# A change to a kernel

A Trainium2 kernel in raw Bass. Each change is traced through the code before it is run; then its result is given, and at the end why.

## The inputs

From the reference program:

~~~python
D_MODEL = 1024
BATCH = 1
SEQ = 256
DEPTH = 2
CHUNK = 64
EPS = 1e-6
POOL_WINDOWS = (2, 4, 8, 16)
POOL_GROUP = D_MODEL // 4
POOL_WIDTH = 4 * POOL_GROUP
SGU_LEN = 128
SGU_HEAD_DIM = 128
SGU_WIDTH = D_MODEL
SGU_HEADS = SGU_WIDTH // SGU_HEAD_DIM
GLA_HEADS = 4
GLA_KW = D_MODEL // 2
GLA_VW = D_MODEL
GLA_DK = GLA_KW // GLA_HEADS
GLA_DV = GLA_VW // GLA_HEADS
GLA_RANK = 16
GLA_TAU = 16.0
SB_HEAD_DIM = 128
SB_WIDTH = D_MODEL
SB_HEADS = SB_WIDTH // SB_HEAD_DIM
SB_QBLOCK = 128
EVEN_SIZES = (POOL_WIDTH, SGU_WIDTH, SGU_WIDTH, POOL_WIDTH + SGU_WIDTH)
ODD_SIZES = (GLA_KW, GLA_KW, GLA_VW, GLA_RANK, SB_WIDTH, SB_WIDTH, SB_WIDTH, GLA_VW + SB_WIDTH)
EVEN_IN = sum(EVEN_SIZES)
ODD_IN = sum(ODD_SIZES)
EVEN_MIX = POOL_WIDTH + SGU_WIDTH
ODD_MIX = GLA_VW + SB_WIDTH
N_EVEN = (DEPTH + 1) // 2
N_ODD = DEPTH // 2
DEPTH_2 = 1
HEAD_DIM = 64
ATTN_GROUPS = ((128, 1), (512, 4), (2048, 16))
N_GROUPS = len(ATTN_GROUPS)
ATTN_HEADS_PER_GROUP = 4
Q_BLOCK = 128
def setup_inputs(seed=0):
    out = dict(first_inputs(seed))
    for name, value in second_inputs(seed + 1).items():
        if name != "x":
            out[name + "_2"] = value
    return out
def setup_inputs(seed=0):
    import zlib
    import numpy as np
    out = dict(_drawn_inputs(seed))
    spreads = {}
    factors = {'pool_scale': 3.112,
     'sgu_norm_g': 7.547,
     'gla_gate_b': 7.145,
     'gla_norm_g': 6.054,
     'rwkv_k_k_2': 40.212,
     'rwkv_k_a_2': 3.747,
     'rwkv_ln_w_2': 4.226,
     'rwkv_ln_b_2': 4.034,
     'mix_post_norm_2': 4.131,
     'ffn_pre_norm_2': 12.21,
     'ffn_post_norm_2': 20.811,
     'ple_post_norm_2': 25.306}
    for name, (base, spread) in spreads.items():
        noise = np.random.default_rng([zlib.crc32(name.encode()), seed]).standard_normal(out[name].shape)
        drawn = base * np.exp(spread * noise) if base else spread * noise
        out[name] = __import__('jax').numpy.asarray(drawn.astype(out[name].dtype))
    for name, factor in factors.items():
        out[name] = (out[name] * factor).astype(out[name].dtype)
    return out
~~~

## The kernel

This version passes the check below. Parts that the changes do not touch are left out, as marked.

~~~python
from contextlib import ExitStack
import numpy as np
import concourse.bass as bass
from concourse import mybir
from concourse.alu_op_type import AluOpType as ALU
ACT = mybir.ActivationFunctionType
AX = mybir.AxisListType
F32 = mybir.dt.float32
F32R = mybir.dt.float32r
U32 = mybir.dt.uint32
P = 128
T = 256
D = 1024
KD = D // P
UNIT = 2048
CB = 256
RAW = 3
SPL = 3
NBANK = 4
EPS = 1e-6
WINDOWS = (2, 4, 8, 16)
PAD = max(WINDOWS)
ADA_PE = (1, 3, 5)
ADA_DVE = [n for n in range(24) if n not in ADA_PE]
GLA_H, GLA_C, GLA_TAU = 4, 64, 16.0
SB_H = 8
AT_G, AT_H, HD = 3, 4, 64
AT_W = AT_H * HD
AT_SPANS = ((128, 1), (512, 4), (2048, 16))
RW_H, RW_C = 8, 128
# ... lines 31 to 33 left out
def constants():
    p = np.arange(P)
    row, col = p[:, None], p[None, :]
    t = np.arange(T)
    f = lambda a: np.ascontiguousarray(a, np.float32)
# ... lines 39 to 44 stand in the diff
        "from_here": f(row >= col),
        "gla_mask": f(np.tile((row <= col) & (row // GLA_C == col // GLA_C), (1, 2))),
        "gla_run": f(np.tile(t % GLA_C != 0, (P, 1))),
        "rw_run": f(np.tile(t % RW_C != 0, (P, 1))),
        "sb_mask": f(np.concatenate([row < col, np.ones((P, P)), row < col], 1)),
# ... lines 50 to 68 left out
    return out
def layout(sizes):
    at, places = 0, {}
    for name, n in sizes:
# ... lines 73 to 79 stand in the diff
CONST_PLACES = [layout([(k, constants()[k].shape[1]) for k in ph]) for ph in PHASES]
CONST_AT = [sum(c[1] for c in CONST_PLACES[:i]) for i in range(5)]
ROWS_A, NROWS_A = layout([("ada_b", 48), ("norm_g", 16), ("pool_scale", 8), ("sgu_norm_g", 8), ("gla_gate_b", 4),
                          ("gla_norm_g", 8), ("final_g", 8)])
ROWS_B, NROWS_B = layout([("mix_pre_norm_2", 8), ("rwkv_mu_2", 14), ("rwkv_w0_2", 4), ("rwkv_a0_2", 4),
                          ("rwkv_k_k_2", 4), ("rwkv_k_a_2", 4), ("rwkv_r_k_2", 4), ("rwkv_ln_w_2", 4),
                          ("rwkv_ln_b_2", 4), ("mix_post_norm_2", 8), ("ffn_pre_norm_2", 8),
                          ("ffn_post_norm_2", 8), ("ple_post_norm_2", 8)])
WORK, SPARE = 58, 100
S_ = dict(sq=0, h=8, r=34, k=38, v=42, xx=56, zr=16, zk=21, zv=26, zx=31, lora=52,
# ... lines 90 to 97 stand in the diff
          rs=SPARE + 30, glr=SPARE + 31, st=SPARE + 16, att=SPARE + 22)
def program(nc, ins, consts, out):
    x_in = ins["x"].rearrange("a (n p) d -> p (a n) d", p=P)
    out_t = out.rearrange("a (n p) d -> p (a n) d", p=P)
    units, jobs, schedule, ada_count = [], {}, [], [0]
    def unit(w, k0, nk, c0, nc_, ada=None):
        units.append(dict(src=w[k0 * P:(k0 + nk) * P, c0:c0 + nc_].rearrange("(k p) n -> p k n", p=P),
                          nk=nk, n=nc_, ada=ada, order=len(units), index=sum(u["ada"] is None for u in units)))
        return len(units) - 1
    def job(name, kind, i, layout_, unit_list, nk, x0, ready, col=0, k0=0, blocks=(P, P), x_of=None):
        steps = [(u, k0 + k, x_of[n * nk + k] if x_of else x0 + n * nk + k) for n, u in enumerate(unit_list) for k in range(nk)]
        jobs[name, i] = dict(order=len(jobs), kind=kind, i=i, layout=layout_, steps=steps, ready=ready, col=col,
                             blocks=blocks, name=name)
        schedule.append(("job", (name, i)))
    def early(name, i):
        assert schedule[-1] == ("job", (name, i))
        schedule[-1] = ("project", (name, i))
    def finish(name, i):
        schedule.append(("evacuate", (name, i)))
    def proj(name, kind, w, c0, n, x0, ready, layout_="F", kparts=1):
        for i in range(n):
            us = [unit(w, KD * kp, KD, c0 + i * CB, CB) for kp in range(kparts)]
            job(name, kind, i, layout_, us, KD, x0, ready)
    def step(name, i=None):
        schedule.append(("step", (name, i)))
# ... lines 123 to 129 left out
    def even(name, kind, w, c0, layout_="F"):
# ... lines 131 to 162 left out
        us = [unit(ins["even_out_w"][0], KD * kp, KD, i * CB, CB) for kp in (1, 0)]
        job("eo", "residual", i, "F", us, KD, None, lambda xc: ("y_lo", 1 + (xc - 16) // 2 if xc >= 16 else 5 + (xc - 8) // 2),
            x_of=[16 + k for k in range(KD)] + [8 + k for k in range(KD)])
    def odd(name, kind, c0, i, layout_="F", n=CB, blocks=(P, P)):
# ... lines 167 to 185 left out
    order = [("sk", "copy", 3088, 0), ("sv", "copy_t", 4112, 0)]
    for i in range(1, 4):
        order += [("sq", "copy", 2064, i), ("sk", "copy", 3088, i), ("sv", "copy_t", 4112, i)]
    for n, (name, kind, c0, i) in enumerate(order):
# ... lines 190 to 203 left out
    def second(name, kind, c0, i, layout_="F", n=CB, blocks=(P, P)):
# ... lines 205 to 290 left out
    for i in range(0, 4, 2):
        us = unit(ins["w_rwkv_up_2"][0], 0, 4, i * CB, 2 * CB)
        for k in range(2):
            job("ru", "up", i + k, "F", [us], 4, 8, lambda xc: ("mixed_lo", 1), col=k * CB)
        if i == 0:
# ... lines 296 to 321 stand in the diff
    for j in jobs.values():
        for u in sorted({u for u, _, _ in j["steps"]}):
            visits += 1
            units[u]["visited"] = visits
        j["projected"] = visits
    ctx = ExitStack()
    with ctx:
# ... lines 329 to 331 left out
        def S(name):
            if name not in sems:
                sems[name] = ctx.enter_context(nc.semaphore(name))
            return sems[name]
        raw = sb("raw", [P, RAW, UNIT])
        w_hi = sb("w_hi", [P, SPL, UNIT], F32R)
        w_lo = sb("w_lo", [P, SPL, UNIT], F32R)
# ... lines 339 to 346 left out
        small = sb("small", [P, 64])
        rstd = sb("rstd", [P, T])
        s0 = sb("s0", [P, 4, HD])
        work = sb("work", [P, WORK, T])
        h_hi = sb("h_hi", [P, KD, T], F32R)
        h_lo = sb("h_lo", [P, KD, T], F32R)
        with nc.sbuf_tensor("spare", [P, 32, T], F32) as spare:
            pass
        y_hi = sb("y_hi", [P, 16, T], F32R)
        y_lo = sb("y_lo", [P, 16, T], F32R)
        PJ = [ctx.enter_context(nc.psum_tensor(f"pj{i}", [P, 512], F32)) for i in range(NBANK)]
        M = [ctx.enter_context(nc.psum_tensor(f"m{i}", [P, 512], F32)) for i in range(4)]
        def ar(c, n=1):
            return work[:, c:c + n, :] if c < SPARE else spare[:, c - SPARE:c - SPARE + n, :]
        def flat(c, n):
            return ar(c, n).rearrange("p c t -> p (c t)")
        def K(name):
            for ph, (places, _) in enumerate(CONST_PLACES):
                if name in places:
                    a, n = places[name]
                    return (cst, flat(E_["inv"], 4), cst_phase, cst_phase)[ph][:, a:a + n]
            raise KeyError(name)
        def vec(name, i=0, n=1):
            places, half = (ROWS_A, 0) if name in ROWS_A else (ROWS_B, 1)
            return cols[:, half, places[name][0] + i:places[name][0] + i + n]
# ... lines 372 to 374 left out
        def operand(part, xc):
            h, y = ((h_hi, y_hi), (h_lo, y_lo))[part]
            return h[:, xc, :] if xc < KD else y[:, xc - KD, :]
        def evacuated(eng, key):
            n = jobs[key]["order"]
            eng.wait_ge(S(f"evacuated{n % NBANK}"), n // NBANK + 1)
        def projected(eng, key):
            eng.wait_ge(S("projected"), jobs[key]["projected"])
        def split_done(eng, i):
            eng.wait_ge(S(f"split{i % SPL}"), i // SPL + 1)
        def bank_of(key):
            return PJ[jobs[key]["order"] % NBANK]
# ... lines 387 to 410 left out
        s0_flat = s0[:, :, :].rearrange("p b d -> p (b d)")
# ... lines 412 to 420 left out
        small_zero = small[:, 40:41]
        eps_col = small[:, 41:42]
# ... lines 423 to 429 left out
        lora = flat(S_["lora"], 4).rearrange("p (w n) -> p w n", w=2)
        vt = flat(S_["vt"], 4).rearrange("p (c n) -> p c n", c=2)
        bt, kbt = flat(S_["bt"], 2), flat(S_["kbt"], 2)
# ... lines 433 to 438 stand in the diff
            return flat(at, 5 if n == 4 else 3)[:, 0:n * (T + 1)].rearrange("p (b t) -> p b t", b=n)
        def rset(s):
            c = S_["sets"] + 16 * s
# ... lines 442 to 451 left out
        def sc(n):
            return flat(S_["sc"] + 3 * (n % 2), 3)[:, 0:(n % 2 + 1) * 384]
        def pt(n):
# ... lines 455 to 457 left out
        def normed_at(n):
            return ar((E_["h"], O_["h"], S_["h"], S_["h"], S_["h"])[n], 8)
# ... lines 460 to 468 left out
        def run(steps, job_part, split_to, ada_part=None):
# ... lines 470 to 537 left out
            def link(ins_):
                count[0] += 1
                ins_.then_inc(S(name), 1)
                eng.wait_ge(S(name), count[0])
# ... lines 542 to 554 left out
        def _(act):
# ... lines 556 to 573 left out
            def squares(n, src, sq, wait):
                for q in range(4):
                    wait(act, q)
                    nc.scalar.activation(ar(sq + 2 * q, 2), src[:, 2 * q:2 * q + 2, :], ACT.Square).then_inc(S("squares"), 1)
                link(nc.scalar.activation(small[:, 44:45], eps_col, ACT.Sqrt))
                act.wait_ge(S("sum_sq"), n + 1)
                nc.scalar.activation(rstd[:, :], M[0][:, 0:T], ACT.Sqrt, bias=eps_col, scale=1.0 / D).then_inc(S("rstd"), 1)
            def upper(n):
                for k in range(KD):
                    act.wait_ge(S("normed"), 8 * n + k + 1)
                    nc.scalar.activation(h_hi[:, k, :], normed_at(n)[:, k, :], ACT.Copy).then_inc(S("operand_hi"), 1)
# ... lines 585 to 708 left out
            def turn_bk():
                for c in range(2):
                    act.wait_ge(S("bk_turned"), c + 1)
                    nc.scalar.activation((bt, kbt)[c], M[2 + c][:, :], ACT.Copy).then_inc(S("bkt"), 1)
            def solve_w(c):
                act.wait_ge(S("rw_w0"), c + 1)
                link(nc.scalar.activation(w0_all[:, 0:T], M[0][:, 0:T], ACT.Copy))
                nc.scalar.activation(w0_all[:, T:2 * T], M[1][:, 0:T], ACT.Copy).then_inc(S("w0"), 1)
            def solve_u(c):
                act.wait_ge(S("rw_u0"), c + 1)
                nc.scalar.activation(u_all, M[2][:, :], ACT.Copy).then_inc(S("u0"), 1)
            def solve_y(c):
                act.wait_ge(S("rw_y"), c + 1)
                act.wait_ge(S("roped"), 6)
                nc.scalar.activation(y_f[:, :, c * P:(c + 1) * P], M[3][:, :].rearrange("p (b t) -> p b t", b=4), ACT.Copy).then_inc(S("yr"), 1)
            def gn_var():
                act.wait_ge(S("gn_c"), 1)
                nc.scalar.activation(flat(S_["gsum"], 4), flat(S_["y"], 4), ACT.Square).then_inc(S("gn_sq"), 1)
                act.wait_ge(S("gn_ss"), 1)
                for q in range(2):
                    nc.scalar.activation(flat(S_["grs2"] + 2 * q, 2), M[q + 2][:, :], ACT.Ln, bias=gn_eps_col, scale=1.0 / HD).then_inc(S("gn_ln"), 1)
                act.wait_ge(S("gn_ln"), 2)
                nc.scalar.activation(flat(S_["grs2"], 4), flat(S_["grs2"], 4), ACT.Exp, scale=-0.5).then_inc(S("gn_rs"), 1)
            def gn_mean():
                nc.scalar.activation(xx[0:96, 1, :], xx[0:96, 1, :], ACT.Sigmoid).then_inc(S("gate_x"), 1)
            def at_s(n):
                act.wait_ge(S("at_max"), n + 1)
                nc.scalar.activation(sc(n), sc(n), ACT.Exp, bias=small[:, 20 + n:21 + n], accum_out=small[:, 28 + n:29 + n]).then_inc(S("at_exp"), 1)
            def at_t(n):
                act.wait_ge(S("at_turned"), n + 1)
                if n % 2 == 0:
                    nc.scalar.activation(pt(n)[:, 0:384], M[2][:, 0:384], ACT.Copy).then_inc(S("at_pt"), 2)
                else:
                    nc.scalar.activation(pt(n)[:, 0:512], M[2][:, :], ACT.Copy).then_inc(S("at_pt"), 1)
                    nc.scalar.activation(pt(n)[:, 512:768], M[3][:, 0:T], ACT.Copy).then_inc(S("at_pt"), 1)
            def at_o(n):
                h, i = n // 2, n % 2
                half = slice(HD * (h % 2), HD * (h % 2 + 1))
                act.wait_ge(S("at_o"), n + 1)
# ... lines 748 to 778 stand in the diff
                kind = j["kind"]
                if kind in ("copy", "copy_t", "copy16"):
                    projected(act, key)
                    if kind == "copy":
                        if key[0] == "ea":
                            act.wait_ge(S("pad_zero"), 3)
                            to = a_pad[:, 2 * i:2 * i + 2, PAD:]
                        else:
                            to = ar(dest[key[0]] + 2 * i, 2)
                        fr = b[:, :].rearrange("p (c t) -> p c t", c=2)
                    elif kind == "copy_t":
                        to = flat(dest[key[0]], 6 if key[0] == "av" else 8).rearrange("p (n d) -> p n d", n=2)[:, :, i * CB:(i + 1) * CB]
                        fr = b[:, :].rearrange("p (c t) -> p c t", c=2)
                    else:
                        to, fr = flat(O_["glr"], 1)[0:16, :], b[0:16, 0:T]
                    done_reading(nc.scalar.activation(to, fr, ACT.Copy), key)
                two = b[:, :].rearrange("p (c t) -> p c t", c=2)
# ... lines 796 to 804 left out
                if kind == "rope":
# ... lines 806 to 810 left out
                    for g in range(4):
                        to_ = slice(32 * g, 32 * g + 32)
                        fr_ = slice(32 * (g ^ 1), 32 * (g ^ 1) + 32)
                        nc.scalar.activation(sw_[to_, :], b[fr_, :], ACT.Copy).then_inc(S("swapped"), 1)
                if kind == "sigmoid":
# ... lines 816 to 818 left out
                    c = S_["gate"] + (0 if key[0] == "wga" else 8) + 2 * i
                    done_reading(nc.scalar.activation(ar(c, 2), two, ACT.Sigmoid), key)
                if kind == "up" and key[0] == "au":
                    act.wait_ge(S("merged"), i + 1)
# ... lines 823 to 837 stand in the diff
                    if g >= 2:
                        act.wait_ge(S("y_f"), g - 1)
                    done_reading(nc.scalar.activation(gate_tmp("sg", g), two, ACT.Silu if kind == "gate" else ACT.Relu), key)
                    act.wait_ge(S("y_f"), g + 1)
                    c = gate_mix[key[0]](i)[1] if kind == "gate" else 2 * (i % 8)
                    if key == ("fi", 8):
                        projected(act, ("fo0", 3))
                    nc.scalar.activation(y_hi[:, c:c + 2, :], gate_tmp("yt", g), ACT.Copy).then_inc(S("y_hi"), 1)
# ... lines 846 to 852 left out
        def _(dve):
# ... lines 854 to 856 left out
            def modulation_part(u):
# ... lines 858 to 868 left out
                for k in range(1, KD):
                    i_ = V.scalar_tensor_tensor(out=acc, in0=w[:, k, :], scalar=silu_c[:, k:k + 1], in1=acc, op0=ALU.mult, op1=ALU.add)
# ... lines 871 to 891 left out
                V.tensor_tensor(h_lo[:, k, :], normed_at(n)[:, k, :], h_hi[:, k, :].bitcast(F32), ALU.subtract).then_inc(S("operand_ready"), 1)
            def inverse_root(stat):
                dve.wait_ge(S("rstd"), stat + 1)
                link(V.reciprocal(rstd[:, :], rstd[:, :]))
            scaled = [0]
            def apply_norm(stat, n, src, dst, gain, shift=None):
                inverse_root(stat)
                for k in range(KD + 3):
                    if k < KD:
                        V.scalar_tensor_tensor(out=dst[:, k, :], in0=src[:, k, :], scalar=gain(k), in1=rstd[:, :], op0=ALU.mult,
                                               op1=ALU.mult).then_inc(S("normed" if shift is None else "scaled"), 1)
                        scaled[0] += shift is not None
                    if shift is not None and 1 <= k <= KD:
                        dve.wait_ge(S("scaled"), scaled[0] - (k < KD))
                        V.tensor_scalar(dst[:, k - 1, :], dst[:, k - 1, :], shift(k - 1), None, ALU.add).then_inc(S("normed"), 1)
                    if k >= 3:
                        lower(n, k - 3)
# ... lines 909 to 952 left out
                    V.tensor_tensor(w_t[:, 4 * b:4 * b + 4, :], M[1 + b][:, :].rearrange("p (h t) -> p h t", h=4), bc(K("upto"), 4), ALU.mult).then_inc(S("sgu_w"), 1)
# ... lines 954 to 978 left out
                V.tensor_tensor(y_lo[:, 0:8, :], lev[0][:, :, PAD:], y_hi[:, 0:8, :].bitcast(F32), ALU.subtract).then_inc(S("p_lo"), 1)
# ... lines 980 to 1000 left out
            def gla_decay():
# ... lines 1002 to 1009 left out
                V.tensor_tensor(flat(O_["t1"], 4).rearrange("p (c t) -> p c t", t=GLA_C), la[:, :, GLA_C - 1:GLA_C].broadcast_to([P, 16, GLA_C]), la, ALU.subtract).then_inc(S("gla_rest"), 1)
# ... lines 1011 to 1014 left out
            def gla_att(h):
# ... lines 1016 to 1020 left out
                us = [M[1][:, 0:T], M[0][:, T:2 * T], M[1][:, T:2 * T]]
# ... lines 1022 to 1027 left out
            def gla_n(h):
                dve.wait_ge(S("gla_rs"), h + 1)
                dve.wait_ge(S("gla_o"), h + 1)
# ... lines 1031 to 1036 left out
            def sb_z(h):
                dve.wait_ge(S("sb_l1p"), h + 1)
                dve.wait_ge(S("sb_zs"), h + 1)
                if h >= 1:
                    dve.wait_ge(S("sb_c_done"), h)
                link(V.scalar_tensor_tensor(out=sbw(2), in0=sbw(0), scalar=0.0, in1=sbw(1), op0=ALU.max, op1=ALU.add))
                V.tensor_tensor(sbw(2), sbw(2), K("sb_mask"), ALU.mult).then_inc(S("sb_l"), 1)
# ... lines 1044 to 1058 stand in the diff
                for name in names:
                    _, to, n, mu = shifted[name]
                    for i in range(2 if n == 4 else 1):
                        evacuated(dve, (name, i))
                    z = zpad(name)
                    to = flat(to, n).rearrange("p (b t) -> p b t", b=n)
# ... lines 1065 to 1072 left out
                V.tensor_copy(small[:, 9:10], small_zero).then_inc(S("shift"), 1)
# ... lines 1074 to 1082 left out
            def decays():
# ... lines 1084 to 1086 left out
                    link(V.tensor_tensor_scan(flat(S_["cs"] + b, 1), K("rw_run"), flat(S_["sw"] + b, 1), 0.0, ALU.mult, ALU.add))
                cs = flat(S_["cs"], 4).rearrange("p (b t) -> p b t", t=RW_C)
# ... lines 1089 to 1091 left out
                V.tensor_tensor(flat(S_["cs"], 4), flat(S_["cc"], 4), flat(S_["sw"], 4), ALU.subtract).then_inc(S("cc"), 1)
# ... lines 1093 to 1156 left out
                link(V.tensor_tensor(tt_, tt_, bc(K("ident"), 4), ALU.add))
# ... lines 1158 to 1160 left out
                V.tensor_tensor(t_, t_, bc(K("ident"), 4), ALU.add).then_inc(S("rw_t0"), 1)
# ... lines 1162 to 1181 left out
            def gn_mean():
                for q in range(2):
                    dve.wait_ge(S("gn_sum"), q + 1)
                    y2 = flat(S_["y"] + 2 * q, 2)
                    i_ = V.scalar_tensor_tensor(out=y2, in0=M[q][:, :], scalar=-1.0 / HD, in1=y2, op0=ALU.mult, op1=ALU.add)
                    if q == 0:
                        link(i_)
                i_.then_inc(S("gn_c"), 1)
                dve.wait_ge(S("gn_c"), 1)
            def gn_var():
# ... lines 1192 to 1196 left out
            def rw_gate():
                for q in range(2):
                    dve.wait_ge(S("rw_g"), q + 1)
                    y2 = flat(S_["y"] + 2 * q, 2)
                    i_ = V.tensor_tensor(y2, y2, M[2 + q][:, :], ALU.mult)
                    if q == 0:
                        link(i_)
                i_.then_inc(S("rw_out"), 1)
                dve.wait_ge(S("rw_out"), 1)
            def at_s(n):
# ... lines 1207 to 1209 left out
                dve.wait_ge(S("at_s"), n + 1)
# ... lines 1211 to 1214 left out
                V.tensor_reduce(small[:, 20 + n:21 + n], sc(n), AX.X, ALU.max, negate=True).then_inc(S("at_max"), 1)
                dve.wait_ge(S("at_exp"), n + 1)
                link(V.reciprocal(small[:, 28 + n:29 + n], small[:, 28 + n:29 + n]))
                V.tensor_scalar(sc(n), sc(n), small[:, 28 + n:29 + n], None, ALU.mult).then_inc(S("at_p"), 1)
            def mixed():
                dve.wait_ge(S("mixed_hi"), 1)
# ... lines 1221 to 1249 stand in the diff
                i, b = j["i"], bank_of(key)
                kind = j["kind"]
                if kind == "rope":
                    n = ropes.index(key)
                    dve.wait_ge(S("swapped"), 4 * n + 4)
                    to = ar(S_["q" if key[0] == "aq" else "ak"] + 2 * i, 2)
# ... lines 1256 to 1259 left out
                    V.tensor_tensor(to, to, sw_, ALU.add).then_inc(S("roped"), 1)
                if kind == "up":
                    projected(dve, key)
                    two = b[:, :].rearrange("p (c t) -> p c t", c=2)
# ... lines 1264 to 1268 left out
                    else:
                        done_reading(V.tensor_tensor(ga, two, ga, ALU.mult), key)
                        evacuated(dve, key)
                        evacuated(dve, ("ru", i))
# ... lines 1273 to 1279 stand in the diff
                    done_reading(V.tensor_tensor(f_, b[:, :].rearrange("p (c t) -> p c t", c=2), f_, ALU.add), key)
# ... lines 1281 to 1286 stand in the diff
                    evacuated(dve, key)
                    c = 2 * (i % 8)
                    if g >= 2:
                        dve.wait_ge(S("y_lo"), g - 1)
                    V.tensor_tensor(gate_tmp("yt", g), gate_tmp("sg", g), gate_tmp("sg", g), ALU.mult).then_inc(S("y_f"), 1)
                    dve.wait_ge(S("y_hi"), g + 1)
                    V.tensor_tensor(y_lo[:, c:c + 2, :], gate_tmp("yt", g), y_hi[:, c:c + 2, :].bitcast(F32), ALU.subtract).then_inc(S("y_lo"), 1)
                if kind == "gate":
# ... lines 1295 to 1303 left out
                    if g >= 2:
                        dve.wait_ge(S("y_lo"), g - 1)
                    V.tensor_tensor(gate_tmp("yt", g), gate_tmp("sg", g), mix, ALU.mult).then_inc(S("y_f"), 1)
                    dve.wait_ge(S("y_hi"), g + 1)
                    V.tensor_tensor(y_lo[:, c:c + 2, :], gate_tmp("yt", g), y_hi[:, c:c + 2, :].bitcast(F32), ALU.subtract).then_inc(S("y_lo"), 1)
# ... lines 1309 to 1315 left out
                if kind == "residual":
                    projected(dve, key)
                    layer = 0 if key[0] == "eo" else 1
                    for fb in range(2):
                        xc = x[:, 2 * i + fb, :]
# ... lines 1321 to 1331 left out
        def _(pe):
            def turn(to, src):
                n = src.shape[0]
                return nc.tensor.transpose(to, src, K("ident")[0:n, 0:n])
            def sum_squares(n, sq):
                for k in range(KD):
                    if k % 2 == 0:
                        pe.wait_ge(S("squares"), 4 * n + k // 2 + 1)
                    m = nc.tensor.matmul(M[0][:, 0:T], K("ones"), ar(sq + k)[:, 0, :], start=(k == 0), stop=(k == KD - 1))
                m.then_inc(S("sum_sq"), 1)
# ... lines 1342 to 1392 left out
            def gla_att(h):
# ... lines 1394 to 1401 left out
                us = [M[1][:, 0:T], M[0][:, T:2 * T], M[1][:, T:2 * T]]
                for c in range(3):
                    half = slice(GLA_C * (c % 2), GLA_C * (c % 2 + 1))
                    m = nc.tensor.matmul(us[c], kt[half, h, c // 2, :], gv_tok[half, c // 2, h * T:(h + 1) * T], start=True, stop=True)
                m.then_inc(S("gla_att"), 1)
            def gla_o(h):
# ... lines 1408 to 1419 left out
            def gla_n(h):
# ... lines 1421 to 1424 left out
                    m = nc.tensor.matmul(M[3][:, 0:T], K("ones"), flat(O_["sqt"] + vh, 1), start=(vh == 0), stop=(vh == 1))
                m.then_inc(S("gla_ss"), 1)
            def sb_z(h):
# ... lines 1428 to 1432 left out
                    pe.wait_ge(S("sb_l1p"), h)
                q, k = flat(O_["sqq"] + h, 1), flat(O_["skk"] + h, 1)
                nc.tensor.matmul(M[0][:, 0:T], k[:, 0:P], q, start=True, stop=True)
# ... lines 1436 to 1449 stand in the diff
                for b in range(4):
                    m = nc.tensor.matmul(M[2 + b // 2][:, (b % 2) * T:(b % 2 + 1) * T], lora[0:32, 0, b * P:(b + 1) * P], xx[0:32, 0, :], start=True, stop=True)
                m.then_inc(S("lora_w"), 1)
            def lora_a():
                for b in range(4):
                    m = nc.tensor.matmul(M[b // 2][:, (b % 2) * T:(b % 2 + 1) * T], lora[32:64, 0, b * P:(b + 1) * P], xx[32:64, 0, :], start=True, stop=True)
                m.then_inc(S("lora_a"), 1)
            def head_sums(banks, src, sem_name, each=False):
                for b in range(4):
                    m = nc.tensor.matmul(M[banks + b // 2][:, (b % 2) * T:(b % 2 + 1) * T], K("ones_head"), flat(src + b, 1), start=True, stop=True)
# ... lines 1460 to 1608 left out
            def at_o(n):
# ... lines 1610 to 1622 left out
                m.then_inc(S("at_o"), 1)
            def turn_p():
                pe.wait_ge(S("p_in"), 16)
# ... lines 1626 to 1629 left out
            def sb_c(h):
# ... lines 1631 to 1633 left out
                nc.tensor.matmul(M[1][:, 0:384], K("from_here"), sbw(2), start=True, stop=False, skip_group_check=True)
                nc.tensor.matmul(M[1][:, P:2 * P], K("ones"), sbw(2)[:, 2 * P:3 * P], start=False, stop=True, skip_group_check=True).then_inc(S("sb_c_done"), 1)
            def sb_o(h):
                pe.wait_ge(S("sb_w"), h + 1)
                evacuated(pe, ("sv", h // 2))
                if h == 0:
                    pe.wait_ge(S("gla_sq"), GLA_H)
                    pe.wait_ge(S("gla_o"), GLA_H)
                if h >= 1:
# ... lines 1643 to 1649 stand in the diff
            def ada_unit(u):
                layer, blk, n = units[u]["ada"]
                if n == 0:
# ... lines 1653 to 1664 left out
                for fb in range(2):
                    to = M[3][:, 24 * layer + blk + fb:24 * layer + blk + fb + 1]
                    if n in ADA_PE:
                        for k in range(KD):
                            m = nc.tensor.matmul(to, w[:, k, fb * P:(fb + 1) * P], silu_c[:, k:k + 1], start=(k == 0), stop=(k == KD - 1))
# ... lines 1670 to 1680 stand in the diff
                order_ = [(s, fb) for s in range(len(steps_)) for fb in range(len(blocks))]
                if not together:
                    order_.sort(key=lambda sf: (sf[1], sf[0]))
                for at, (s, fb) in enumerate(order_):
# ... lines 1685 to 1687 left out
                    if fb == 0:
                        pe.wait_ge(S(j["ready"](xc)[0]), j["ready"](xc)[1])
                    wh, wl = (w[:, un["index"] % SPL, k * un["n"]:(k + 1) * un["n"]] for w in (w_hi, w_lo))
                    xh, xl = operand(0, xc), operand(1, xc)
                    if j["layout"] == "F":
                        c = j["col"] + sum(blocks[:fb])
                        to, cs = b[0:width, fb * T:(fb + 1) * T], slice(c, c + width)
                        pairs = ((wh[:, cs], xh), (wh[:, cs], xl), (wl[:, cs], xh))
                    else:
                        ts = slice(fb * P, (fb + 1) * P)
                        cs = slice(j["col"], j["col"] + CB)
                        to = b[:, fb * CB:(fb + 1) * CB]
# ... lines 1700 to 1703 left out
                    if at + 1 == len(order_) or (together and steps_[order_[at + 1][0]][0] != u):
                        m.then_inc(S("projected"), 1)
            run(steps, run_job, None, ada_unit)
            for q in (0, 2, 1, 3):
                pe.wait_ge(S("x_update"), 28 + 4 * (q % 2))
# ... lines 1709 to 1719 left out
    arrays, ins = {}, {}
# ... lines 1721 to 1723 left out
        ins[name] = nc.dram_tensor(f"in_{name}_dram", a.shape, _mybir.dt.from_np(a.dtype), kind="ExternalInput").ap()
# ... lines 1725 to 1732 left out
~~~

## The check

Each version is built for the chip and then run in the instruction-level simulator with its race detector on. The run must end, and the outputs must be finite and agree with the reference within bounds. A version can fail by a data race, a semaphore race, a deadlock, NaN or inf, wrong values, a read of memory that it has not written, or a refusal by the build. The simulator fills memory that was never written with NaN and refuses most reads of bytes that still belong to an earlier tile.

## Change 1, to the kernel above

~~~diff
--- before.py
+++ after.py
@@ -39,6 +39,7 @@
     out = {
         "ident": f(row == col),
         "ones": f(np.ones((P, P))),
+        "mean": f(np.full((P, P), 1.0 / D)),
         "ones_head": f(row // HD == col // HD),
         "upto": f(row <= col),
         "before": f(row < col),
@@ -73,7 +74,7 @@
         places[name] = (at, n)
         at += n
     return places, at
-BASE = ("ident", "ones", "ones_head", "before", "upto", "from_here")
+BASE = ("ident", "ones", "mean", "ones_head", "before", "upto", "from_here")
 ODD_ONLY = ("gla_mask", "gla_run", "sb_mask", "sb_neg")
 PHASES = (BASE, ("inv_count",), ODD_ONLY,
           tuple(k for k in constants() if k not in BASE + ODD_ONLY + ("inv_count",)))
@@ -90,8 +91,9 @@
           sw=12, a=8, cs=25, cc=29, er=SPARE, kk=SPARE + 4, rn=SPARE + 8, kt=SPARE + 12, rk=SPARE + 16,
           ar=0, b=8, kb=12, bonus=SPARE + 20, vt=SPARE + 24, bt=SPARE + 28, kbt=SPARE + 30, sets=16, y=48,
           gsum=0, grs2=8, q=SPARE, ak=SPARE + 6, av=SPARE + 12, swap=50,
-          gate=16, sc=32, pt=38, oa=44, m=0, o=32, osq=40, sg=16, yt=20, f=24, p_in=40, p=42, e=44)
+          gate=16, sc=32, pt=38, oa=44, m=0, o=32, osq=0, sg=16, yt=20, f=24, p_in=46, p=8, e=44)
 N_ROW_LOADS = 22
+STATS = dict(o=(4, 1), x=(5, 3), f=(6, 4), e=(7, 5))
 E_ = dict(v=0, a=8, lev1=17, lev2=26, u=35, wraw=43, wt=47, bb=51, sq=0, h=35, vsq=35, sg=26, yt=30, z=34, inv=SPARE + 8)
 O_ = dict(q=0, ki=4, sqq=8, skk=16, svv=24, sb=32, sg=40, yt=44, sq=8, h=16,
           k=SPARE, v=SPARE + 4, kt=SPARE + 12, t1=SPARE + 16, la=SPARE + 20, e=SPARE + 24, sqt=SPARE + 28,
@@ -296,26 +298,38 @@
             ua = unit(ins["w_attn_up_2"][0], 0, 2, 0, 4 * CB)
         for k in range(2):
             job("au", "up", i + k, "F", [ua], 2, 12, lambda xc: ("mixed_lo", 2), col=(i + k) * CB)
+    def ple_part(half):
+        us = unit(ins["w_ple_2"][0], 0, 2, half * 2 * CB, 2 * CB)
+        for i in range(2):
+            job("pe", "ple", 2 * half + i, "F", [us], 2, (14, 6)[half], lambda xc: ("p_lo", 2 + half), col=i * CB)
+            early("pe", 2 * half + i)
+    step("turn_p")
     proj("wo", "out", ins["w_out_2"][0], 0, 4, 16, lambda xc: ("merged_lo", (xc - 16) // 2 + 1))
     step("mix_post")
+    ple_part(0)
     step("ffn_pre")
+    for i in range(2):
+        finish("pe", i)
     for half in range(2):
         for i in range(8):
             job("fi", "relu2", 8 * half + i, "F", [unit(ins["w_ff_in_2"][0], 0, KD, (8 * half + i) * CB, CB)], KD, 0, HR(3))
+            if (half, i) == (0, 2):
+                step("ffn_stat")
+        if half == 0:
+            jobs["fi", 0]["pair"], jobs["fi", 1]["paired"] = ("fi", 1), True
         for i in range(4):
             us = [unit(ins["w_ff_out_2"][0], 16 * half + 8 * kp, KD, i * CB, CB) for kp in range(2)]
             job(f"fo{half}", f"ffn{half}", i, "F", us, KD, 8, lambda xc, half=half: ("y_lo", 16 + 8 * half + (xc - 8) // 2 + 1))
-    step("turn_p")
+            if (half, i) == (1, 1):
+                step("split_p")
     step("ffn_post")
-    us = unit(ins["w_ple_2"][0], 0, 2, 0, 4 * CB)
-    for i in range(4):
-        job("pe", "ple", i, "F", [us], 2, 8, lambda xc: ("p_lo", 2), col=i * CB)
-        early("pe", i)
-    for i in range(4):
+    ple_part(1)
+    step("ple_x")
+    for i in range(2, 4):
         finish("pe", i)
-    step("ple_x")
     for i in range(4):
         job("pg", "ple_gate", i, "F", [unit(ins["w_ple_gate_2"][0], 0, KD, i * CB, CB)], KD, 0, HR(4))
+    jobs["pg", 0]["pair"], jobs["pg", 1]["paired"] = ("pg", 1), True
     step("ple_post")
     step("store")
     visits = 0
@@ -433,6 +447,8 @@
         y_f = flat(S_["y"], 4).rearrange("p (b t) -> p b t", b=4)
         av_tok = flat(S_["av"], 6).rearrange("p (n d) -> p n d", n=2)
         oa = ar(S_["oa"], 2)
+        p_t = M[1][:, :].rearrange("p (c t) -> p c t", c=2)
+        ffn_eps = s0_flat
         log_decay = -KAPPA
         def zpad(name):
             at, _, n, _ = shifted[name]
@@ -748,31 +764,43 @@
                 nc.scalar.activation(oa[half, h // 2, i * P:(i + 1) * P], M[1][half, T:T + P], ACT.Copy).then_inc(S("at_oa"), 1)
             def mixed():
                 act.wait_ge(S("rw_out"), 1)
+                act.dma_start(ar(S_["p_in"], 2), ins["p_2"][0, 0].rearrange("(n p) d -> p n d", p=P)).then_inc(S("p_in"), 16)
                 nc.scalar.activation(y_hi[:, 0:4, :], ar(S_["y"], 4), ACT.Copy).then_inc(S("mixed_hi"), 1)
                 act.wait_ge(S("at_oa"), 2 * AT_H)
                 nc.scalar.activation(y_hi[:, 4:6, :], oa, ACT.Copy).then_inc(S("mixed_hi"), 1)
-            def mix_post():
-                squares(4, ar(S_["o"], 8), S_["osq"], lambda e, q: evacuated(e, ("wo", q)))
+            def root(name, bias=eps_col):
+                act.wait_ge(S("sum_sq"), STATS[name][0] + 1)
+                link(nc.scalar.activation(rstd[:, :], M[0][:, 0:T], ACT.Ln, bias=bias))
+                nc.scalar.activation(rstd[:, :], rstd[:, :], ACT.Exp, scale=-0.5).then_inc(S("rstd"), 1)
             def ffn_pre():
-                squares(5, x, S_["sq"], lambda e, q: e.wait_ge(S("x_update"), 8 + 2 * q + 2))
-                upper(3)
-            def ffn_post():
-                squares(6, ar(S_["f"], 8), S_["sq"], lambda e, q: evacuated(e, ("fo1", q)))
+                root("o")
+                for k in range(KD):
+                    act.wait_ge(S("x_update"), 8 + k + 1)
+                    nc.scalar.activation(h_hi[:, k, :], x[:, k, :], ACT.Identity, bias=small_zero, scale=vec("ffn_pre_norm_2", k)).then_inc(S("operand_hi"), 1)
+                for q in range(4):
+                    nc.scalar.activation(ar(S_["sq"] + 2 * q, 2), x[:, 2 * q:2 * q + 2, :], ACT.Square).then_inc(S("squares"), 1)
+            def ple_post():
+                link(nc.scalar.activation(small[:, 44:45], eps_col, ACT.Ln))
+                root("e")
             def turn_p():
+                link(nc.scalar.activation(small[:, 44:45], eps_col, ACT.Ln))
                 act.wait_ge(S("p_turned"), 1)
-                nc.scalar.activation(flat(S_["p"], 2), M[1][:, :], ACT.Copy).then_inc(S("p_t"), 1)
+                nc.scalar.activation(y_hi[:, 6:8, :], p_t, ACT.Copy).then_inc(S("p_hi"), 1)
+                nc.scalar.activation(ar(S_["p"], 2), p_t, ACT.Copy).then_inc(S("p_t"), 1)
+            def split_p():
                 act.wait_ge(S("p_t"), 1)
-                projected(act, ("fo1", 3))
-                nc.scalar.activation(y_hi[:, 0:2, :], ar(S_["p"], 2), ACT.Copy).then_inc(S("p_hi"), 1)
+                projected(act, ("fi", 15))
+                nc.scalar.activation(h_hi[:, 6:8, :], ar(S_["p"], 2), ACT.Copy).then_inc(S("p_hi"), 1)
             def ple_x():
+                root("f", small_zero)
                 for k in range(KD):
+                    if k == 6:
+                        projected(act, ("pe", 3))
                     act.wait_ge(S("x_update"), 16 + k + 1)
                     nc.scalar.activation(h_hi[:, k, :], x[:, k, :], ACT.Copy).then_inc(S("operand_hi"), 1)
-            def ple_post():
-                squares(7, ar(S_["e"], 8), S_["sq"], lambda e, q: e.wait_ge(S("ple"), q + 1))
             steps = dict(mix_pre=mix_pre, shift_x=shift_x, lora_w=lora_w, lora_a=lora_a, decays=decays, key_sq=key_sq, key_norms=key_norms, turn_v=turn_v, turn_bk=turn_bk, solve_w=solve_w, solve_u=solve_u, solve_y=solve_y,
-                         gn_mean=gn_mean, gn_var=gn_var, at_s=at_s, at_t=at_t, at_o=at_o, mixed=mixed, mix_post=mix_post, ffn_pre=ffn_pre, ffn_post=ffn_post,
-                         turn_p=turn_p, ple_x=ple_x, ple_post=ple_post, load_x=load_x, first_sum=first_sum, params=params, norm=norm, final_norm=final_norm, sgu_v=sgu_v, windows=windows, gla_z=gla_z, gla_decay=gla_decay, gla_kt=gla_kt, gla_o=gla_o, gla_n=gla_n, sb_z=sb_z, sb_c=sb_c, sb_o=sb_o)
+                         gn_mean=gn_mean, gn_var=gn_var, at_s=at_s, at_t=at_t, at_o=at_o, mixed=mixed, ffn_pre=ffn_pre,
+                         turn_p=turn_p, split_p=split_p, ple_x=ple_x, ple_post=ple_post, load_x=load_x, first_sum=first_sum, params=params, norm=norm, final_norm=final_norm, sgu_v=sgu_v, windows=windows, gla_z=gla_z, gla_decay=gla_decay, gla_kt=gla_kt, gla_o=gla_o, gla_n=gla_n, sb_z=sb_z, sb_c=sb_c, sb_o=sb_o)
             def evac(key):
                 j = jobs[key]
                 i, b = j["i"], bank_of(key)
@@ -823,15 +851,19 @@
                     nc.scalar.activation(y_hi[:, 8 + 2 * i:10 + 2 * i, :], ar(S_["m"] + 2 * i, 2), ACT.Copy).then_inc(S("merged_hi"), 1)
                 if kind in ("out", "ffn0", "ple"):
                     projected(act, key)
+                    if kind == "out":
+                        nc.scalar.activation(ar(S_["osq"] + 2 * i, 2), two, ACT.Square).then_inc(S("squares"), 1)
                     done_reading(nc.scalar.activation(ar(S_[{"out": "o", "ffn0": "f", "ple": "e"}[kind]] + 2 * i, 2), two, ACT.Copy), key)
                 if kind == "ple_gate":
                     projected(act, key)
                     if i >= 2:
                         act.wait_ge(S("ple"), i - 1)
                     done_reading(nc.scalar.activation(ar(S_["sg"] + 2 * (i % 2), 2), two, ACT.Sigmoid), key)
-                if key == ("fi", 1):
-                    act.wait_ge(S("operand_ready"), 32)
-                    act.dma_start(ar(S_["p_in"], 2), ins["p_2"][0, 0].rearrange("(n p) d -> p n d", p=P)).then_inc(S("p_in"), 16)
+                    act.wait_ge(S("ple"), i + 1)
+                    nc.scalar.activation(ar(S_["sq"] + 2 * i, 2), ar(S_["e"] + 2 * i, 2), ACT.Square).then_inc(S("squares"), 1)
+                if kind == "ffn1":
+                    evacuated(act, key)
+                    nc.scalar.activation(ar(S_["sq"] + 2 * i, 2), ar(S_["f"] + 2 * i, 2), ACT.Square).then_inc(S("squares"), 1)
                 if kind in ("gate", "relu2"):
                     g = gates.index(key)
                     projected(act, key)
@@ -1044,15 +1076,26 @@
                 if h >= 1:
                     dve.wait_ge(S("sb_w"), h)
                 link(V.tensor_tensor(sbw(3), sbw(0), K("sb_neg"), ALU.add))
-            def add_normed(stat, src, gain):
-                inverse_root(stat)
-                for k in range(KD + 1):
+            def fold(name, sq, upto):
+                for q in upto:
+                    dve.wait_ge(S("squares"), 4 * STATS[name][0] + q + 1)
+                    if q == 3:
+                        dve.wait_ge(S("sq_acc"), STATS[name][1] - 1)
+                    i_ = V.tensor_tensor(ar(sq, 2), ar(sq, 2), ar(sq + 2 * q, 2), ALU.add)
+                    if q == 1:
+                        link(i_)
+                    else:
+                        i_.then_inc(S("sq_acc"), 1)
+            def add_normed(src, gain, low=None):
+                for k in range(KD + 4):
                     if k < KD:
                         V.scalar_tensor_tensor(out=src[:, k, :], in0=src[:, k, :], scalar=vec(gain, k), in1=rstd[:, :], op0=ALU.mult, op1=ALU.mult).then_inc(S("scaled"), 1)
                         scaled[0] += 1
-                    if k >= 1:
+                    if 1 <= k <= KD:
                         dve.wait_ge(S("scaled"), scaled[0] - (k < KD))
                         V.tensor_tensor(x[:, k - 1, :], x[:, k - 1, :], src[:, k - 1, :], ALU.add).then_inc(S("x_update"), 1)
+                    if low is not None and 3 <= k < KD + 3:
+                        low(k - 3)
             def mix_pre():
                 apply_norm(3, 2, x[:, :, :], normed_at(2), lambda k: vec("mix_pre_norm_2", k))
             def token_shift(names):
@@ -1221,29 +1264,39 @@
                 V.tensor_tensor(y_lo[:, 0:4, :], ar(S_["y"], 4), y_hi[:, 0:4, :].bitcast(F32), ALU.subtract).then_inc(S("mixed_lo"), 1)
                 dve.wait_ge(S("mixed_hi"), 2)
                 V.tensor_tensor(y_lo[:, 4:6, :], oa, y_hi[:, 4:6, :].bitcast(F32), ALU.subtract).then_inc(S("mixed_lo"), 1)
-            def mix_post():
-                add_normed(4, ar(S_["o"], 8), "mix_post_norm_2")
             def ffn_pre():
-                for k in range(KD):
-                    dve.wait_ge(S("x_update"), 8 + k + 1)
-                apply_norm(5, 3, x[:, :, :], normed_at(3), lambda k: vec("ffn_pre_norm_2", k))
-            def ffn_post():
-                add_normed(6, ar(S_["f"], 8), "ffn_post_norm_2")
+                def low(k):
+                    dve.wait_ge(S("operand_hi"), 24 + k + 1)
+                    V.scalar_tensor_tensor(out=h_lo[:, k, :], in0=x[:, k, :], scalar=vec("ffn_pre_norm_2", k), in1=h_hi[:, k, :].bitcast(F32),
+                                           op0=ALU.mult, op1=ALU.subtract).then_inc(S("operand_ready"), 1)
+                dve.wait_ge(S("rstd"), STATS["o"][0] + 1)
+                add_normed(ar(S_["o"], 8), "mix_post_norm_2", low)
+            def ffn_stat():
+                fold("x", S_["sq"], (1, 2, 3))
+                dve.wait_ge(S("sum_sq"), STATS["x"][0] + 1)
+                link(V.tensor_scalar(ffn_eps, M[0][:, 0:T], EPS, EPS ** 0.5, ALU.add, ALU.mult))
+                V.tensor_tensor(ffn_eps, ffn_eps, ffn_eps, ALU.mult).then_inc(S("ffn_eps"), 1)
+            def ple_x():
+                def low(k):
+                    dve.wait_ge(S("operand_hi"), 32 + k + 1)
+                    V.tensor_tensor(h_lo[:, k, :], x[:, k, :], h_hi[:, k, :].bitcast(F32), ALU.subtract).then_inc(S("operand_ready"), 1)
+                dve.wait_ge(S("rstd"), STATS["f"][0])
+                add_normed(ar(S_["f"], 8), "ffn_post_norm_2", low)
             def turn_p():
                 dve.wait_ge(S("p_hi"), 2)
-                V.tensor_tensor(y_lo[:, 0:2, :], ar(S_["p"], 2), y_hi[:, 0:2, :].bitcast(F32), ALU.subtract).then_inc(S("p_lo"), 1)
-            def ple_x():
-                for k in range(KD):
-                    dve.wait_ge(S("operand_hi"), 32 + k + 1)
-                    V.tensor_tensor(h_lo[:, k, :], x[:, k, :], h_hi[:, k, :].bitcast(F32), ALU.subtract).then_inc(S("operand_ready"), 1)
+                V.tensor_tensor(y_lo[:, 6:8, :], p_t, y_hi[:, 6:8, :].bitcast(F32), ALU.subtract).then_inc(S("p_lo"), 1)
+            def split_p():
+                dve.wait_ge(S("p_hi"), 3)
+                V.tensor_tensor(h_lo[:, 6:8, :], ar(S_["p"], 2), h_hi[:, 6:8, :].bitcast(F32), ALU.subtract).then_inc(S("p_lo"), 1)
             def ple_post():
-                add_normed(7, ar(S_["e"], 8), "ple_post_norm_2")
+                dve.wait_ge(S("rstd"), STATS["e"][0])
+                add_normed(ar(S_["e"], 8), "ple_post_norm_2")
             def sb_c(h):
                 dve.wait_ge(S("sb_c_done"), h + 1)
                 V.scalar_tensor_tensor(out=sbw(3), in0=M[1][:, 0:384], scalar=-1.0, in1=sbw(3), op0=ALU.mult, op1=ALU.add).then_inc(S("sb_arg"), 1)
             steps = dict(mix_pre=mix_pre, shift_x=shift_x, shift_k=shift_k, shift_r=shift_r, shift_v=shift_v, decays=decays, key_sq=key_sq, key_norms=key_norms, key_unit=key_unit, rw_inputs=rw_inputs, bonus=bonus,
                          rw_pairs=rw_pairs, rw_pair_t=rw_pair_t, rw_u=rw_u, rw_t=rw_t, solve_y=solve_y, gn_mean=gn_mean, gn_var=gn_var, rw_gate=rw_gate,
-                         at_s=at_s, mixed=mixed, mix_post=mix_post, ffn_pre=ffn_pre, ffn_post=ffn_post, turn_p=turn_p, ple_x=ple_x,
+                         at_s=at_s, mixed=mixed, ffn_pre=ffn_pre, ffn_stat=ffn_stat, turn_p=turn_p, split_p=split_p, ple_x=ple_x,
                          ple_post=ple_post, ada_first=ada_first, ada_rest=ada_rest, ada_last=ada_last, first_scale=first_scale, norm=norm, final_norm=final_norm, sgu_w=sgu_w, sgu_v=sgu_v, windows=windows, sgu_z=sgu_z, gla_z=gla_z, gla_decay=gla_decay, gla_att=gla_att, gla_n=gla_n, sb_z=sb_z, sb_c=sb_c)
             def evac(key):
                 j = jobs[key]
@@ -1273,7 +1326,11 @@
                         V.tensor_tensor(mm, mm, ga, ALU.add).then_inc(S("merged"), 1)
                         dve.wait_ge(S("merged_hi"), i + 1)
                         V.tensor_tensor(y_lo[:, 8 + 2 * i:10 + 2 * i, :], mm, y_hi[:, 8 + 2 * i:10 + 2 * i, :].bitcast(F32), ALU.subtract).then_inc(S("merged_lo"), 1)
+                if kind == "out" and i in (1, 2):
+                    fold("o", S_["osq"], (i,))
                 if kind == "ffn1":
+                    if i in (2, 3):
+                        fold("f", S_["sq"], (i - 1,))
                     projected(dve, key)
                     f_ = ar(S_["f"] + 2 * i, 2)
                     evacuated(dve, ("fo0", i))
@@ -1281,6 +1338,8 @@
                 if kind == "ple_gate":
                     evacuated(dve, key)
                     e_ = ar(S_["e"] + 2 * i, 2)
+                    if i in (2, 3):
+                        fold("e", S_["sq"], (i - 1,))
                     V.tensor_tensor(e_, e_, ar(S_["sg"] + 2 * (i % 2), 2), ALU.mult).then_inc(S("ple"), 1)
                 if kind == "relu2":
                     g = gates.index(key)
@@ -1436,14 +1495,26 @@
                 nc.tensor.matmul(M[0][:, T:T + P], k[:, P:T], q[:, P:T], start=True, stop=True).then_inc(S("sb_z_done"), 1)
             def mix_pre():
                 sum_squares(3, S_["sq"])
+            def mean_square(name, sq, last):
+                if name == "f":
+                    pe.wait_ge(S("ffn_eps"), 1)
+                    nc.tensor.matmul(M[0][:, 0:T], K("ident"), ffn_eps, start=True, stop=False)
+                pe.wait_ge(S("sq_acc"), STATS[name][1])
+                for c in range(2):
+                    m = nc.tensor.matmul(M[0][:, 0:T], K("mean"), ar(sq + c)[:, 0, :], start=(c == 0 and name != "f"), stop=(not last and c == 1))
+                if last:
+                    pe.wait_ge(S("squares"), 4 * STATS[name][0] + 4)
+                    for c in range(6, 8):
+                        m = nc.tensor.matmul(M[0][:, 0:T], K("mean"), ar(sq + c)[:, 0, :], start=False, stop=(c == 7))
+                m.then_inc(S("sum_sq"), 1)
             def mix_post():
-                sum_squares(4, S_["osq"])
-            def ffn_pre():
-                sum_squares(5, S_["sq"])
+                mean_square("o", S_["osq"], True)
+            def ffn_stat():
+                mean_square("x", S_["sq"], False)
             def ffn_post():
-                sum_squares(6, S_["sq"])
+                mean_square("f", S_["sq"], True)
             def ple_post():
-                sum_squares(7, S_["sq"])
+                mean_square("e", S_["sq"], True)
             def lora_w():
                 pe.wait_ge(S("late_in"), 64)
                 pe.wait_ge(S("lora_x"), 1)
@@ -1643,7 +1714,7 @@
                     pe.wait_ge(S("sb_y"), h)
                 nc.tensor.matmul(M[2][:, 0:T], sv_tok[:, 0, h * P:(h + 1) * P], sbw(4)[:, 0:T], start=True, stop=False, skip_group_check=True)
                 nc.tensor.matmul(M[2][:, P:T], sv_tok[:, 1, h * P:(h + 1) * P], sbw(4)[:, T:T + P], start=False, stop=True, skip_group_check=True).then_inc(S("sb_o_done"), 1)
-            steps = dict(mix_pre=mix_pre, mix_post=mix_post, ffn_pre=ffn_pre, ffn_post=ffn_post, ple_post=ple_post, lora_w=lora_w, lora_a=lora_a,
+            steps = dict(mix_pre=mix_pre, mix_post=mix_post, ffn_stat=ffn_stat, ffn_post=ffn_post, ple_post=ple_post, lora_w=lora_w, lora_a=lora_a,
                          key_norms=key_norms, turn_v=turn_v, bonus=bonus, turn_bk=turn_bk, rw_pairs=rw_pairs, rw_pair_t=rw_pair_t, rw_u=rw_u, rw_t=rw_t,
                          solve_w=solve_w, solve_u=solve_u, solve_y=solve_y, gn_mean=gn_mean, gn_var=gn_var, rw_gate=rw_gate, at_s=at_s, at_t=at_t, at_o=at_o, turn_p=turn_p,
                          load_x=load_x, first_sum=first_sum, params=params, norm=norm, final_norm=final_norm, sgu_w=sgu_w, sgu_z=sgu_z, gla_z=gla_z, gla_kt=gla_kt, gla_att=gla_att, gla_o=gla_o, gla_n=gla_n, sb_z=sb_z, sb_c=sb_c, sb_o=sb_o)
@@ -1670,11 +1741,35 @@
                     else:
                         m = nc.tensor.matmul(to, ada_acc[a % 2][:, fb * P:(fb + 1) * P], K("ones")[:, 0:1], start=True, stop=True)
                 m.then_inc(S("ada_used"), 1)
+            def bank_free(key):
+                n = jobs[key]["order"]
+                if n >= NBANK:
+                    pe.wait_ge(S(f"evacuated{n % NBANK}"), n // NBANK)
+            def run_pair(keys):
+                for k in range(KD):
+                    for key in keys:
+                        j = jobs[key]
+                        b, un = bank_of(key), units[j["steps"][k][0]]
+                        xc = j["steps"][k][2]
+                        if k == 0:
+                            bank_free(key)
+                            split_done(pe, un["index"])
+                        pe.wait_ge(S(j["ready"](xc)[0]), j["ready"](xc)[1])
+                        wh, wl = (w[:, un["index"] % SPL, k * CB:(k + 1) * CB] for w in (w_hi, w_lo))
+                        for fb in range(2):
+                            cs, to = slice(fb * P, (fb + 1) * P), b[:, fb * T:(fb + 1) * T]
+                            nc.tensor.matmul(to, wh[:, cs], operand(0, xc), start=(k == 0 and fb == 0), stop=False, skip_group_check=True)
+                            nc.tensor.matmul(to, wh[:, cs], operand(1, xc), start=False, stop=False, skip_group_check=True)
+                            m = nc.tensor.matmul(to, wl[:, cs], operand(0, xc), start=False, stop=(k == KD - 1), skip_group_check=True)
+                        if k == KD - 1:
+                            m.then_inc(S("projected"), 1)
             def run_job(key):
                 j = jobs[key]
-                n = j["order"]
-                if n >= NBANK:
-                    pe.wait_ge(S(f"evacuated{n % NBANK}"), n // NBANK)
+                if "pair" in j:
+                    run_pair((key, j["pair"]))
+                if "pair" in j or "paired" in j:
+                    return
+                bank_free(key)
                 b = bank_of(key)
                 blocks, steps_ = j["blocks"], j["steps"]
                 together = len(set(blocks)) == 1
~~~

### Trace

1. Hunks in order.
- `constants`, `BASE`: adds "mean", 128 fp32 columns (512 B per partition).
- Slots: `osq` 40→0, `p_in` 40→46, `p` 42→8; new `STATS`.
- Schedule: `turn_p` before `wo`; `ple_part(0)` after `mix_post`; `ffn_stat` after fi 2; `split_p` after fo1 1; fi 0/1 and pg 0/1 paired.
- Views: `p_t` on M[1], `ffn_eps` on `s0`.
- ACT: p DMA in `mixed`; `root`; new `ffn_pre`, `turn_p`, `split_p`, `ple_x`; squares moved into `evac`.
- DVE: `fold`, `add_normed` with `low`, `ffn_stat`, new steps.
- PE: `mean_square` on M[0]; `bank_free`, `run_pair`.

2. Constants. `layout` recomputes all places from `PHASES`, so "mean" is found through `K`. Growth is 512 B; allocations are partly left out, so no total can be formed.

3. p load. ACT waits `rw_out` 1, then loads work 46..47. `oa` is 44..45 and `y` 48..51, so neither is touched. Set 1 (`16 + 16*s`, 32..47) belongs to the recurrence, which `rw_out` follows; `sc` ends at 37, and `pt` starts at 38, at most three slots per turn. Its exact extent is left out. PE `turn_p` waits `p_in` 16, the full DMA count.

4. Is M[1] free for the turn? ACT's `at_o` reads M[1]. PE reaches `turn_p` after the `au` jobs, which wait `mixed_lo` 2; DVE gives that after `mixed_hi` 2, which ACT gives after `at_oa` 2*AT_H. The matmul order on PE does the rest.

5. Counts of `p_hi`. DVE `turn_p` waits 2 as before, and `windows` shows `p_lo` already once incremented in the first program. So `p_hi` goes 1→2 (`turn_p`) →3 (`split_p`), `p_lo` likewise, and the jobs wait `2 + half` = 2, 3. Consistent.

6. Operand places. Half 0 uses x0=14, so y chunks 6, 7, where `turn_p` puts p. `y_hi` lies over `spare`, so chunks 6..7 are `ak` and `y_lo` 6..7 is SPARE+22..23; both users ended before PE passed `au`. fi 3 rewrites `y_hi[6:8]` after `projected`, behind pe 0/1 in PE order. Half 1 uses x0=6: `split_p` writes h 6..7 after `projected(fi 15)`. `ple_x` overwrites them only after `projected(pe 3)` at k=6, and `h_lo` follows `operand_hi`.

7. Two engines on M[1]. ACT writes `y_hi` from `p_t`, increments `p_hi`, then reads `p_t` again for work 8..9; DVE, released by `p_hi` 2, reads `p_t` too. Nothing separates the ACT second read from the DVE read, same bank and quadrants. As memory order this is read against read: no byte changes. The Trainium skill's PSUM page does say that ScalarE and VectorE reads of one bank × quadrant collide on the chip, reads included. Whether the simulator's detector counts two reads is not stated. This stays open as a risk.

8. `squares`: four statistics precede, so 16. `out` evacs bring 20, `ffn_pre` 24, `ffn1` 28, `ple_gate` 32. `fold("o")` i=1 waits 18, i=2 waits 19; PE waits 20. x waits 22, 23, 24; f 26, 27, then 28; e 30, 31, then 32. All match `4*STATS+q+1`.

9. `sq_acc`: o q=2 gives 1; x q=2 gives 2, q=3 waits 2 and gives 3; f gives 4; e gives 5. PE waits 1, 3, 4, 5. Every q=1 is linked before q=2 reads the accumulator. For o, f, e PE adds slots 0,1 (q 0..2) and 6,7 (q=3); for x the fold covers all four. No part is lost or doubled.

10. Slots 0..7 reused. `osq` overlies `m`; a `wo` job reads merged chunks up to `merged_lo` 4, so `projected(wo)` proves `m` read. x squares follow root "o" and hence `sum_sq` 5. f squares follow `evacuated(fo1)`, given by DVE after it waited `sum_sq` 6. e squares follow root "f". Closed.

11. M[0]. For x the last matmul has `stop=(not last and c == 1)`, true at c=1, so the group closes before DVE reads it. f starts with `ident` on `ffn_eps`, start=True, then accumulates with start=False to c=7. `ffn_eps` sem protects both the operand and DVE's read. e starts only after `sq_acc` 5, behind root "f". Ordered.

12. Values. fi now takes x·g without the root r. relu2 makes f larger by 1/r², so its normalisation needs EPS/r⁴ = EPS(ms+EPS)². DVE computes ((ms+EPS)·EPS^0.5)². Ident adds it to M[0], root "f" uses bias `small_zero`, and exp(-0.5·ln) equals the former reciprocal root. The "mean" matrix supplies 1/D. `ffn_eps` has 4·64=256 columns, equal to T. Algebra holds.

13. `rstd`: 4 before, then 5, 6, 7; DVE waits 4+1, 6, 7. The x statistic gives none, which matches the unshifted f and e waits. The Exp follows the Ln through `link`.

14. `add_normed`, 12 trips. k=0 scales; k=1 updates x chunk 0; k=3 calls low(0), which waits `operand_hi` 25, which needs `x_update` 9 from k=1. k=10 calls low(7); k=11 does nothing. No cycle. `x_update` ends 16, 24, 32 as the tail expects.

15. `run_pair`. At k=0, fb=0 start=True clears the whole bank's bits, so fb=1 overwrites on columns T..2T. Last k increments `projected` for fi 0 then fi 1, the order of `visits`. fi 0/1 need banks of wo 2/3; fi 2 needs pe 0, finished after `ffn_pre`. pe 2/3 need fo1 0/1, evacuated already. Two units must be split together; SPL is 3, and the slots needed were last held by earlier visited units. How far ahead `run` splits is left out, so a hang there is not shown.

16. Late slots. pe 0/1 evacs write e 44..47 after PE has read `p_in`. p at 8..9 is outside sq 0..7, sg 16, yt 20 and f 24, so `split_p` finds it intact. pg: ACT squares e after `ple` i+1; DVE's i=2 fold waits 30, already issued by ACT before its sigmoid 2. No circular wait.

17. Weighing. No certain fault appears. The riskiest new access is `turn_p` on M[1]: PE's write to both readers is closed by `p_turned` and by `p_hi` 2, but ACT and DVE reads may overlap; a detector that counts them would report a bank conflict. Behind it stands the unseen split lookahead for pairs. The forecast is that the version passes.

Verdict before the run: it passes the check (chance of passing: 66 in 100).

### Result

The version failed with a data race.

~~~text
PsumBankConflict: PSUM bank conflict (core 0): DVE READ(m1) and the earlier Activation READ(m1) both use PSUM bank 5, partitions 0-31, and nothing orders them: the earlier instruction is Activation instruction #420 and engine DVE is only synchronized with Activation instructions through #419.
Prior Instruction I-1348 : ACT Activation out=[dt.float32@work_set+2048:[[14848, 128], [1, 512]]] in=[dt.float32@m1_set:[[512, 128], [1, 512]], 0, 1, 0] func=ActivationFunctionType.Copy  update:S[p_t]++1
Current Instruction I-3268 : DVE TensorTensor wait:S[p_hi]>=2 out=[dt.float32r@y_lo_set+1536:[[4096, 128], [1, 512]]] in=[dt.float32@m1_set:[[512, 128], [1, 512]], dt.float32@y_hi_set+1536:[[4096, 128], [1, 512]]] op=AluOpType.subtract  update:S[p_lo]++1
~~~

## Trying a fix

Step 7 of the trace already found this. ACT I-1348 is its second `p_t` read, updating `p_t`; DVE I-3268 waits only `p_hi` 2. DVE is therefore synchronized through #419, not #420. Both reads use `m1`, bank 5. DVE must also wait for `p_t` 1.

~~~diff
--- before.py
+++ after.py
@@ -1285,4 +1285,5 @@
             def turn_p():
                 dve.wait_ge(S("p_hi"), 2)
+                dve.wait_ge(S("p_t"), 1)
                 V.tensor_tensor(y_lo[:, 6:8, :], p_t, y_hi[:, 6:8, :].bitcast(F32), ALU.subtract).then_inc(S("p_lo"), 1)
             def split_p():
~~~

The new wait puts DVE's read after both ACT reads of `M[1]`. ACT raises `p_t` without waiting for DVE in `turn_p`, so no cycle arises, and `p_t` has only one increment. No count or space changes. The other shared reads of `M[0]` are separated by `sum_sq`, `sq_acc` and `ffn_eps`. The remaining risk is a fault hidden behind this one, such as the left-out split order for the pairs. Chance of passing: 77 in 100.

The patched version passed the check.

The run confirms that the added wait on `p_t` removes the conflict and that no hang or other fault that the check can see hid behind it; the patched version was not run on a chip. The patch cures the fault: DVE's read of M[1] now follows both ACT reads. It gives up only the overlap of the second ACT read with DVE's subtraction. DVE still reads PSUM directly, as the change intended.

## Why change 1 failed

The rule comes from the Trainium skill's PSUM page: accesses of two engines to one bank × quadrant must be ordered, reads against reads included.

Before the change, ACT read M[1] once, into `flat(S_["p"], 2)`, and DVE subtracted from the SBUF copy `ar(S_["p"], 2)`, so the two never shared the bank here.

A chip can be harmed too: the page measured overlapping ScalarE and VectorE reads raising `PSUM_COLLISION` and mostly returning wrong data.

The trace in hindsight. Step 7 found the exact pair and then let it go. "As memory order this is read against read: no byte changes" holds for the bytes of M[1] but does not settle the case: the page it cites says colliding readers mostly get wrong data. It left open whether the detector counts two reads, and so treated a disorder that it had established as a mere "risk", although the page counts read against read on one bank × quadrant as a collision.

Step 17 carries this on with "No certain fault appears" and the forecast of a pass. Its remark that PE's write is "closed by `p_turned` and by `p_hi` 2" is true, but those waits do not order the two readers with each other, and it says itself that the reads may overlap. The counts in steps 8, 9, 13 and 14 recount correctly. The split lookahead that step 17 ranks behind it is untouched in the patched version, which did not hang.

To carry over. When a change makes ScalarE and VectorE both access the same 32-partition quadrant of one PSUM bank, check that semaphore waits order every access of one engine against the other's, since two reads collide as well; an increment on the first of two reads covers only the first.
